# A change to a kernel

A Trainium2 kernel in Tile. Each change is traced through the code before it is run; then its result is given, and at the end why.

## The inputs

From the reference program:

~~~python
D_MODEL = 1024
BATCH = 1
SEQ = 1024
DEPTH = 1
CHUNK = 64
N_MIXERS = 3
N_HEADS = 16
HEAD_DIM = D_MODEL // N_HEADS
Q_BLOCK = 128
SG_CHUNK = 128
SG_WIDTH = D_MODEL
SG_GROUPS = 8
SG_GROUP_DIM = SG_WIDTH // SG_GROUPS
CONV_WIDTH = 31
D_FF = 4 * D_MODEL
N_A = (DEPTH + 2) // N_MIXERS
N_B = (DEPTH + 1) // N_MIXERS
N_C = DEPTH // N_MIXERS
EPS = 1e-6
D_MIX = D_MODEL
D_POOL = D_MIX // 4
POOL_WINDOWS = (2, 4, 8, 16)
N_POOL_GROUPS = len(POOL_WINDOWS)
POOL_GROUP = D_POOL // N_POOL_GROUPS
D_RWKV = D_MIX - D_POOL
HEAD_SIZE = 64
N_RWKV_HEADS = D_RWKV // HEAD_SIZE
D_DECAY_LORA = 64
D_AAA_LORA = 64
D_GATE_LORA = 128
D_RWKV_IN = 3 * D_RWKV + D_DECAY_LORA + D_AAA_LORA + D_GATE_LORA
D_IN = D_POOL + D_RWKV_IN
N_GROUPS = 4
EXPERTS_PER_GROUP = 8
N_EXPERTS = N_GROUPS * EXPERTS_PER_GROUP
TOP_K = 2
D_EXPERT = D_MODEL // 4
ROW_BLOCK = 128
LN_EPS = 1e-5
LNX_EPS = 64e-5
DEEPNORM_ALPHA = (2.0 * DEPTH) ** 0.25
DEEPNORM_BETA = (8.0 * DEPTH) ** -0.25
def setup_inputs(seed=0):
    out = dict(first_inputs(seed))
    for name, value in second_inputs(seed + 1).items():
        if name != "x":
            out[name + "_2"] = value
    return out
def setup_inputs(seed=0):
    import zlib
    import numpy as np
    out = dict(_drawn_inputs(seed))
    spreads = {}
    factors = {'norm_mix': 4.219,
     'fox_q_norm': 5.695,
     'fox_k_norm': 6.257,
     'a0_2': 4.622,
     'k_k_2': 23.644,
     'k_a_2': 3.193,
     'lnx_b_2': 28.92,
     'ln1_b_2': 3.768,
     'router_group_b_2': 4.998,
     'router_expert_b_2': 7.635,
     'ln2_b_2': 5.52,
     'w_up_2': 4.148,
     'lnx_g_2': 3.401}
    for name, (base, spread) in spreads.items():
        noise = np.random.default_rng([zlib.crc32(name.encode()), seed]).standard_normal(out[name].shape)
        drawn = base * np.exp(spread * noise) if base else spread * noise
        out[name] = __import__('jax').numpy.asarray(drawn.astype(out[name].dtype))
    for name, factor in factors.items():
        out[name] = (out[name] * factor).astype(out[name].dtype)
    return out
~~~

## The kernel

This version passes the check below. Parts that the changes do not touch are left out, as marked.

~~~python
from contextlib import ExitStack, nullcontext
import concourse.bass as bass
import concourse.tile as tile
from concourse import mybir
from concourse.masks import make_identity
F = mybir.dt.float32
R = mybir.dt.float32r
I32 = mybir.dt.int32
AF = mybir.ActivationFunctionType
ALU = mybir.AluOpType
AX = mybir.AxisListType
PSUM = bass.MemoryType.PSUM
DRAM = bass.MemoryType.DRAM
P = 128
T = 1024
D = 1024
KT = 8
# ... lines 18 to 38 left out
        self.ident = self.ident_r.bitcast(F)
# ... lines 40 to 61 left out
    def pool(self, name, bufs, space=bass.MemoryType.SB, side=None):
        return self.tc.tile_pool(name=name, bufs=bufs, space=space, side=side, reuse_waits="tile")
    def uid(self, s):
        self.n += 1
        return f"{s}_{self.n}"
# ... lines 67 to 73 left out
        nc.vector.tensor_tensor(lo, raw, hi.bitcast(F), op=ALU.subtract)
        return hi, lo
    PRODUCT_STEPS = 8
    def product_steps(self, ps, w, f0, xh, xl, halves=(0, 1), rows=(0, 1)):
# ... lines 78 to 86 left out
    def product(self, psum, tag, w, f0, xh, xl, halves=(0, 1)):
        ps = [psum.tile([P, HB], F, tag=tag, name=self.uid(tag)) for _ in halves]
        for _ in self.product_steps(ps, w, f0, xh, xl, halves):
# ... lines 90 to 93 left out
        mm(ps, wh, xh, start=start, stop=False)
        mm(ps, wh, xl, start=False, stop=False)
        mm(ps, wl, xh, start=False, stop=stop)
# ... lines 97 to 102 left out
        nc.vector.tensor_tensor(lo, x, hi.bitcast(F), op=ALU.subtract)
    def columns(self, dst, psum, name, rows):
        return self.turned_columns(dst, psum, name, self.column_rows(rows, self.nc.sync), sum(n for _, n in rows))
    def column_rows(self, rows, queue):
        stage = self.wts.tile([P, P], F, name=self.uid("colrow"), tag="colrow", bufs=1)
        at = 0
# ... lines 109 to 114 left out
        ps = psum.tile([P, HB], F, name=self.uid("colps"), tag="sm")
# ... lines 116 to 140 left out
    ps = psum.tile([P, HB], F, tag="sm", name=K.uid("adps"))
# ... lines 142 to 146 left out
def modulated(K, a, xd):
    nc = K.nc
    hi, lo = K.acts
    with ExitStack() as s:
# ... lines 151 to 155 left out
        xs = xpool.tile([P, KT, T], F, name="xs")
# ... lines 157 to 213 left out
        def applied(c):
            for k in range(4 * c, 4 * c + 4):
                for th in range(2):
                    sl = slice(th * HB, (th + 1) * HB)
                    scale, bias = gs[:, k:k + 1], K.mod[:, k:k + 1]
# ... lines 219 to 224 left out
        K.b_ada = cols[:, 8:56]
        norm_mix, K.norm_mlp = cols[:, 56:64], cols[:, 64:72]
        K.gq = K.first.tile([P, 1], F, name="gq")
        nc.vector.tensor_scalar(K.gq, gains[:, 0:1], 0.125, None, op0=ALU.mult)
        K.gk = gains[:, 1:2]
# ... lines 230 to 233 left out
        K.cact = K.first.tile([P, 8], F, name="cact")
        nc.vector.tensor_tensor(K.cact, cols[:, 0:8], e, op=ALU.mult)
        K.mod = K.first.tile([P, 48], F, name="mod")
# ... lines 237 to 248 left out
    K.first = es.enter_context(K.pool("first", 1))
# ... lines 250 to 260 left out
    def add(self, gen, pace=None, lead=0.0):
# ... lines 262 to 279 left out
        while self.streams and not (until is not None and until in self.marks):
# ... lines 281 to 297 left out
def fox(K, a, h, xd, es):
# ... lines 299 to 302 left out
    K.od = K.dram.tile([KT, P, T], F, name="od")
# ... lines 304 to 306 left out
    with ExitStack() as s:
# ... lines 308 to 340 left out
        nc.scalar.activation(fe, fe, AF.Exp, scale=-1.0)
# ... lines 342 to 344 left out
        on = pool.tile([NH, T], F, name="fone", tag="vl", bufs=2)
        nc.vector.memset(on, 1.0)
        nc.vector.tensor_tensor_scan(fz, on, fe, 0.0, op0=ALU.mult, op1=ALU.add)
        nc.vector.tensor_copy(nfr, fz)
        nc.vector.tensor_tensor(fe, fz, nfr.bitcast(F), op=ALU.subtract)
# ... lines 350 to 354 left out
        of = lambda i: ep if i < 2 else cp
# ... lines 356 to 369 left out
        half = [slice(th * HB, (th + 1) * HB) for th in range(2)]
        def projections():
            for p in range(8):
                for j in (1, 0, 2):
                    ps = [pj.tile([P, HB], F, tag="pj", name=K.uid("pj")) for _ in range(2)]
                    it = K.product_steps(ps, w, j * D + p * P, hh, hl)
                    for g in range(K.PRODUCT_STEPS):
                        before = {1: ("values", p - 1, 0), 0: ("values", p - 1, 1), 2: ("operands", p, 1)}[j]
                        yield dict(cost=1.3, need=(before,) if g == 5 and before[1] >= 0 else ())
# ... lines 379 to 381 left out
                        if g in (5, 7):
                            th = (g - 5) // 2
                            nc.scalar.activation(raws[j, p][:, half[th]], ps[th], AF.Copy)
# ... lines 385 to 387 left out
        def norms():
            for p in range(8):
                for j in (1, 0):
                    yield dict(need=(("raw", j, p, 1),))
                    raw = raws[j, p]
                    for th in range(2):
                        sq = pool.tile([P, HB], F, tag="sq", name=K.uid("sq"), bufs=1)
                        sl = pool.tile([P, HB], R, tag="sql", name=K.uid("sql"), bufs=1)
                        nc.scalar.activation(sq, raw[:, half[th]], AF.Square)
                        sh = pool.tile([P, HB], R, tag="sqh", name=K.uid("sqh"), bufs=1)
                        nc.vector.tensor_copy(sh, sq)
                        nc.gpsimd.tensor_tensor(sl, sq, sh.bitcast(F), op=ALU.subtract)
# ... lines 400 to 403 left out
                        row = pool.tile([2, HB], F, tag="row", name=K.uid("row"), bufs=1)
                        nc.scalar.activation(row, ps[:2], AF.Copy)
# ... lines 406 to 413 left out
                    rr = pool.tile([8, HB], R, tag="sqh", name=K.uid("irb"), bufs=1)
# ... lines 415 to 427 left out
        def operands(j, p, raw, e, th):
# ... lines 429 to 432 left out
            bl, bh = (slice(0, 64), slice(64, 128)) if j == 0 else (slice(64, 128), slice(0, 64))
            nc.scalar.activation(A[0:64, sl], src, AF.Copy)
            nc.scalar.activation(B[bh, sl], src, AF.Copy)
            if e == 0:
                own = A[0:64, sl]
            elif j == 0:
                own = B[bh, sl]
            else:
                own = hr[64:128].bitcast(R)
                nc.scalar.activation(own, src, AF.Copy)
            nc.vector.tensor_tensor(B[bl, sl], src, own.bitcast(F), op=ALU.subtract)
        def values():
            for p in range(8):
                for th in range(2):
                    old = ("att", 2 * p - 3)
                    yield dict(cost=0.5, need=(("raw", 2, p, th),) + ((old,) if old[1] >= 0 else ()), after=0.92, bank="sm", hold=1.6)
# ... lines 449 to 455 left out
                    for j in range(4):
                        nc.tensor.transpose(pst[:, j * P:(j + 1) * P], vt[:, th * HB + j * P:th * HB + (j + 1) * P], K.ident)
                    pv4 = pst.rearrange("p (j e d) -> p j e d", j=4, e=2)
                    nc.scalar.activation(vh[:, th * 4:th * 4 + 4, :, 0:64], pv4, AF.Copy)
                    nc.vector.tensor_tensor(vl[:, th * 4:th * 4 + 4], pv4, vh[:, th * 4:th * 4 + 4, :, 0:64].bitcast(F), op=ALU.subtract)
                    W.mark(("values", p, th))
        def maxima():
            for hd in range(NH):
# ... lines 464 to 485 left out
                nc.tensor.transpose(psm[:KT, :P], mm, K.ident)
# ... lines 487 to 491 left out
        def attention():
            late = []
            def scores(hd, th, st):
                i = hd % NB
                t0 = max(st * P, th * HB)
                wd = (th + 1) * HB - t0
                ps = sc.tile([P, HB], F, tag="sc", name=K.uid("sps"))
                diagonal = st * P >= th * HB
                nc.tensor.matmul(ps[:, :wd], kb[i][:, st * P:(st + 1) * P], qb[i][:, t0:t0 + wd], start=True, stop=False)
                nc.tensor.matmul(ps[:, :wd], ka[i][:, st * P:(st + 1) * P], qa[i][:, t0:t0 + wd], start=False, stop=not diagonal)
# ... lines 502 to 504 left out
                nc.scalar.activation(pe[:, :wd], ps[:, :wd], AF.Exp, bias=nlo[:, st, hd:hd + 1])
# ... lines 506 to 508 left out
                eng = nc.vector if st % 3 == 1 else nc.gpsimd
                eng.tensor_tensor(pl[:, :wd], pe[:, :wd], ph[:, :wd].bitcast(F), op=ALU.subtract)
                late.append((hd, th, st, ph, pl, t0 - th * HB, wd))
            def weighted():
                hd, th, st, ph, pl, o0, wd = late.pop(0)
                vh, vl = vals[hd // 2]
                e, ns = hd % 2, 4 * (th + 1)
                if st == 0:
                    box["po"] = pv.tile([P, HB], F, tag="pv", name=K.uid("pv"))
                po = box["po"]
                nc.tensor.matmul(po[:66, o0:o0 + wd], vh[:, st, e], ph[:, :wd], start=st == 0, stop=False)
                nc.tensor.matmul(po[:64, o0:o0 + wd], vl[:, st, e], ph[:, :wd], start=False, stop=False)
                nc.tensor.matmul(po[:66, o0:o0 + wd], vh[:, st, e], pl[:, :wd], start=False, stop=st == ns - 1)
                if st == ns - 1:
                    finish(hd, th, po)
            def finish(hd, th, po):
# ... lines 525 to 527 left out
                nc.scalar.activation(ot, po[:66], AF.Copy)
# ... lines 529 to 534 left out
                nc.sync.dma_start(rb, rden[hd:hd + 1, sl].to_broadcast([64, HB]))
# ... lines 536 to 551 left out
            for hd, th in turns:
                for st in range(4 * (th + 1)):
                    wd = (th + 1) * HB - max(st * P, th * HB)
                    yield dict(cost=wd / 470, need=(("max", hd), ("values", hd // 2, 1)), after=7.22)
                    scores(hd, th, st)
                    if len(late) > LAG:
                        weighted()
            for _ in range(LAG):
# ... lines 560 to 570 left out
        def parts_of_o():
            for p, t0, t1 in [(p, 0, 2) for p in range(7)] + [(7, 0, 1), (7, 1, 2)]:
                yield dict(need=(("o", p, t1 - 1),), after=10.0, gap=1.0)
                sl = slice(t0 * HB, t1 * HB)
# ... lines 575 to 579 left out
        def outs():
            def weights(g, j):
                return [K.weight(wblock(a["fox_w_out"][0], 4 * j, 4, (2 * g + n) * P, P), 4, P) for n in range(2)]
            def steps(ps, wts, j, n, th, qs):
                for q in qs:
# ... lines 585 to 589 left out
            for g in range(4):
                wts = weights(g, 0)
                for n in range(2):
                    for th in range(2):
                        ps = pj.tile([P, HB], F, tag="pj", name=K.uid("fo"))
                        yield from steps(ps, wts, 0, n, th, range(4))
                        yield dict(need=("gate", "x1"))
                        added(ps, 2 * g + n, half[th])
            for th in range(2):
                sl = half[th]
                total = pool.tile([P, HB], F, tag="adacc", name=K.uid("sumsq"), bufs=1)
                for g in range(4):
                    ps = [pj.tile([P, HB], F, tag="pj", name=K.uid("fo")) for _ in range(2)]
                    wts = weights(g, 1)
                    for n, qs in [(n, qs) for qs in ((0, 1, 2), (3,)) for n in range(2)] if (g, th) == (0, 0) else [(0, range(4)), (1, range(4))]:
                        yield from steps(ps[n], wts, 1, n, th, qs)
                        if qs[-1] == 3:
# ... lines 607 to 609 left out
                            sq = total if f == 0 else pool.tile([P, HB], F, tag="sq", name=K.uid("sq"), bufs=1)
                            nc.scalar.activation(sq, x1[f][:, sl], AF.Square)
                            if f > 0:
                                eng = nc.vector if (f, th) == (7, 1) else nc.gpsimd
                                eng.tensor_tensor(total, total, sq, op=ALU.add)
                W.add(second_norm(th, total))
        def second_norm(th, total):
            sl = half[th]
            h_ = pool.tile([P, HB], R, tag="sqh", name=K.uid("sqh"), bufs=1)
# ... lines 619 to 627 left out
            nc.scalar.activation(sd, ps, AF.Sqrt, bias=eps_col, scale=1.0 / D)
            nc.vector.reciprocal(r, sd)
            for k in range(KT):
# ... lines 631 to 637 left out
                else:
                    nc.scalar.activation(t, t, AF.Identity, bias=sh)
                    nc.scalar.activation(hh[k][:, sl], t, AF.Copy)
# ... lines 641 to 649 left out
def mlp(K, a, x, h):
# ... lines 651 to 653 left out
    with ExitStack() as s:
# ... lines 655 to 658 left out
        acc = [pool.tile([P, HB], F, tag="adacc", name=K.uid("adacc"), bufs=2) for _ in range(2)]
        for b in range(8):
            uh = [pool.tile([P, T], R, tag="uh", name=K.uid("uh")) for _ in range(4)]
            ul = [pool.tile([P, T], R, tag="ul", name=K.uid("ul")) for _ in range(4)]
            if b == 1:
                second_columns(K, a, sm)
            for halves in ((0,), (1,)) if b == 0 else ((0, 1),):
                for j in range(4):
                    for th, ps in zip(halves, K.product(pin, "pin", w1, (b * 4 + j) * P, hh, hl, halves)):
                        sl = slice(th * HB, (th + 1) * HB)
# ... lines 669 to 673 left out
                    if halves == (1,):
                        for k in range(4 * (j % 2), 4 * (j % 2) + 4):
                            ada_load(K, a, 5, j // 2, k, acc[j // 2], pool)
            for f in range(8):
# ... lines 678 to 680 left out
                for th in range(2):
                    sl = slice(th * HB, (th + 1) * HB)
# ... lines 683 to 687 left out
def rsqrt(K, pool, x, n, tag):
# ... lines 689 to 694 left out
    for _ in range(3):
# ... lines 696 to 709 left out
def parts(K, pool, x, tag, low, eng=None):
# ... lines 711 to 713 left out
    (eng or K.nc.gpsimd).tensor_tensor(l, x, h.bitcast(F), op=ALU.subtract)
    return h, l
def inv_root(K, pool, psum, sq, scale, bias, g):
    nc = K.nc
    ps = psum.tile([P, HB], F, tag="sm" + g, name=K.uid("irs"))
    if g:
        nc.tensor.matmul(ps[:2], K.bones.bitcast(F), sq, start=True, stop=True)
    else:
        sh, sl = parts(K, pool, sq, "sqh", "ta")
        nc.tensor.matmul(ps[:2], K.bones, sh, start=True, stop=False)
        nc.tensor.matmul(ps[:2], K.bones, sl, start=False, stop=True)
    row = pool.tile([2, HB], F, tag="sq" + g, name=K.uid("irow"), bufs=1)
    nc.scalar.activation(row, ps[:2], AF.Copy)
    c = pool.tile([P, 8], F, tag="irc" + g, name=K.uid("irc"), bufs=2)
    nc.sync.dma_start(c, row.rearrange("e (c n) -> e c n", n=8))
    if bias is None:
        nc.vector.tensor_scalar(c, c, scale, None, op0=ALU.max)
    else:
        nc.vector.tensor_scalar(c, c, scale, bias, op0=ALU.mult, op1=ALU.add)
# ... lines 733 to 736 left out
    rr = pool.tile([4, HB], R, tag="sq" + g + "h", name=K.uid("irb"), bufs=1)
# ... lines 738 to 740 left out
    nc.tensor.matmul(pb, K.sel, rr, start=True, stop=True)
    return pb
def inv_root_soon(K, pool, psum, sq, scale, bias):
    nc = K.nc
    ps = psum.tile([P, HB], F, tag="smd", name=K.uid("irs"))
    for b in range(4):
        nc.tensor.matmul(ps[:, 2 * b:2 * b + 2], sq[:, b * P:(b + 1) * P], K.bones.bitcast(F), start=True, stop=True)
    c = pool.tile([P, 8], F, tag="ircd", name=K.uid("irc"), bufs=2)
    nc.vector.tensor_scalar(c, ps[:, 0:8], scale, bias, op0=ALU.mult, op1=ALU.add)
    r = rsqrt(K, pool, c, 8, "irrd")
    pb = psum.tile([P, HB], F, tag="smd", name=K.uid("irbc"))
    for b in range(4):
        for e in range(2):
            nc.tensor.matmul(pb[64 * e:64 * e + 64, b * P:(b + 1) * P], r[:, 2 * b + e:2 * b + e + 1].to_broadcast([P, 64]), K.ident,
# ... lines 755 to 774 left out
    K.cols2 = mu, omu, hw0, ha0, hka, bka, kk_c, rk_c, lg, lb, psc
class Pools:
    def __init__(self, one, *others):
        self.one, self.others = one, others
    def tile(self, shape, dt, tag, **more):
        pool = next((p for p, tags in self.others if tag in tags), self.one)
        return pool.tile(shape, dt, tag=tag, **more)
def second_mix(K, a, x, xpool_exit):
    nc, tc = K.nc, K.tc
    CH, NC = 64, 8
    NP = 6
    EC = 0.6065306597126334
    w = a["w_in_2"][0]
    x2d = K.dram.tile([KT, P, T], F, name="x2d")
    mixd = K.dram.tile([KT, P, T], F, name="mixd")
    hi, lo = K.acts
    for k in range(KT):
        for hf in range(2):
            sl = slice(hf * HB, (hf + 1) * HB)
            K.split(hi[k][:, sl], lo[k][:, sl], x[k][:, sl])
        nc.gpsimd.dma_start(x2d[k], x[k])
    xpool_exit()
    K.late = K.ctx.enter_context(K.pool("late", 1, side="right"))
    tail = K.front.enter_context(K.pool("rw_tail", 1))
    with ExitStack() as s:
# ... lines 800 to 806 stand in the diff
        ch = s.enter_context(K.pool("rw_ch", 1, PSUM))
        ob = s.enter_context(K.pool("rw_o", 1, PSUM))
        mu, omu, hw0, ha0, hka, bka, kk_c, rk_c, lg, lb, psc = K.cols2
        bones, sel = K.bones, K.sel
        bb = cst.tile([P, P], R, name="bb")
        b0 = pool.tile([P, P], F, tag="NT", name="bb0")
        nc.vector.memset(b0, 0.0)
        nc.vector.memset(b0[0:64, 0:64], 1.0)
        nc.vector.memset(b0[64:128, 64:128], 1.0)
        nc.vector.tensor_copy(bb, b0)
        mask = cst.tile([P, 2, CH], F, name="cmask")
        nc.vector.memset(mask, 1.0)
        for q in range(2):
            for v in range(2):
                m = mask[64 * q:64 * q + 64, v]
                nc.gpsimd.affine_select(out=m, in_=m, pattern=[[1, CH]], compare_op=ALU.is_gt if v == 0 else ALU.is_ge,
                                        fill=0.0, base=0, channel_multiplier=-1)
        eye = cst.tile([P, CH], F, name="eye")
        for q in range(2):
            nc.vector.tensor_copy(eye[64 * q:64 * q + 64], K.ident[64 * q:64 * q + 64, 64 * q:64 * q + 64])
        reset = cst.tile([P, NC, CH], F, name="reset")
# ... lines 828 to 856 left out
        state = cst.tile([P, CH], F, name="state")
        el = cst.tile([P, NC, CH + 1], F, name="el")
        nc.vector.memset(el[:, :, 0:1], 1.0)
        CS = 4 * (16 * CH + 16)
        bd = K.dram.tile([2, NC, CS], F, name="bd")
        invd = [K.dram.tile([2, NC, CS], F, name=f"invd{i}") for i in range(2)]
        zero = pool.tile([P, 2 * NC * CS // P], F, tag="N", name="zero")
# ... lines 864 to 866 left out
        def diag(d, e):
            v = d[e]
            return bass.AP(tensor=v.tensor, offset=v.offset, ap=[[16 * CH + 16, 4 * NC], [CH, 16], [1, 16]])
        def by_rows(d, e):
            return d[e, :, 0:CH * CH].rearrange("c (s t) -> s c t", t=CH)
        def project(f0):
            return K.product(pj, "pj", w, f0, hi, lo)
        def shifted(ft, out):
            for hf, ps in enumerate(project(256 + ft * P)):
                z = out(hf)
                nc.scalar.activation(z, ps, AF.Copy, scale=omu[:, ft:ft + 1])
                nc.vector.scalar_tensor_tensor(z[:, 1:], ps[:, :HB - 1], mu[:, ft:ft + 1], z[:, 1:], op0=ALU.mult, op1=ALU.add)
                if hf == 1:
# ... lines 880 to 882 left out
        def chunked(t_):
            return t_.rearrange("p (c t) -> p c t", c=NC)
        za = cst.tile([P, T], F, name="za")
        shifted(18, lambda hf: za[:, hf * HB:(hf + 1) * HB])
        nc.scalar.activation(za[0:64], za[0:64], AF.Tanh)
        zg = cst.tile([P, T], F, name="zg")
        shifted(19, lambda hf: zg[:, hf * HB:(hf + 1) * HB])
        nc.scalar.activation(zg, zg, AF.Tanh, scale=0.5)
        nc.vector.tensor_scalar(zg, zg, 0.5, 0.5, op0=ALU.mult, op1=ALU.add)
        for j in range(2):
            for hf, ps in enumerate(project(j * P)):
                pb = pool.tile([P, HB + 16], F, tag="Em", name=K.uid("pb"))
                s2 = pool.tile([P, HB + 16], F, tag="N", name=K.uid("pbs"))
                nc.vector.tensor_copy(pb[:, :16], phist[:, j])
                nc.scalar.activation(pb[:, 16:], ps, AF.Copy)
# ... lines 898 to 901 left out
                steps = ((2, 64, 128),) if j == 0 else ((2, 0, 128), (4, 0, 128), (8, 64, 128))
                win = {0: s2, 64: s2}
                cur = s2
                for n_, (sh, p0, p1) in enumerate(steps):
                    nx = pool.tile([P, HB + 16], F, tag=("NT", "N")[n_ % 2], name=K.uid("pbs"))
# ... lines 907 to 912 left out
                for q in (0, 64):
                    r = slice(q, q + 64)
                    nc.vector.scalar_tensor_tensor(df[r], win[q][r, 16:], icol[r, j], pb[r, 16:], op0=ALU.mult, op1=ALU.subtract)
                    if hf == 0:
# ... lines 917 to 920 left out
                po = pool.tile([P, HB], F, tag="y", name=K.uid("yo"))
                nc.scalar.activation(po, pm, AF.Copy, scale=psc[:, j:j + 1])
                nc.sync.dma_start(mixd[j, :, hf * HB:(hf + 1) * HB], po)
        routing_setup(K, pool)
        def removal_key(p, k):
            c1 = slice(p, p + 1)
            sq = pool.tile([P, HB], F, tag="sq", name=K.uid("sq"))
            nc.scalar.activation(sq, k, AF.Square, scale=kk_c[:, c1])
            pb = inv_root(K, pool, sm, sq, 1e-24, None, "")
            kk = pool.tile([P, HB], F, tag="kk", name=K.uid("kk"), bufs=2)
            nc.vector.scalar_tensor_tensor(kk, k, kk_c[:, c1], pb, op0=ALU.mult, op1=ALU.mult)
            return kk
        def unit(p, hf, r, k, v, kk):
            t0 = hf * HB
            tsl = slice(t0, t0 + HB)
            fs = slice(p * P, (p + 1) * P)
            c1 = slice(p, p + 1)
            ps = sm.tile([P, HB], F, tag="sm", name=K.uid("pw"))
            nc.tensor.matmul(ps, wau[0:64, fs], za[0:64, tsl], start=True, stop=True)
            lw = pool.tile([P, HB], F, tag="lw", name=K.uid("lw"))
            nc.scalar.activation(lw, ps, AF.Tanh, bias=hw0[:, c1], scale=0.5)
            nc.vector.tensor_scalar(lw, lw, 1.0, -0.5 * EC, op0=ALU.add, op1=ALU.mult)
            L = pool.tile([P, HB], F, tag="L", name=K.uid("L"))
            nc.vector.tensor_tensor_scan(L, reset.rearrange("p c t -> p (c t)"), lw, 0.0, op0=ALU.mult, op1=ALU.add)
            nc.scalar.activation(el[:, :, 1:], chunked(L), AF.Exp)
            en = L
            nc.scalar.activation(en, L, AF.Exp, scale=-1.0)
            lam = pool.tile([P, NC], F, tag="lam", name=K.uid("lam"), bufs=3)
            nc.vector.tensor_copy(lam, el[:, :, CH])
            ps = sm.tile([P, HB], F, tag="sm", name=K.uid("pa"))
            nc.tensor.matmul(ps, wau[64:128, fs], za[64:128, tsl], start=True, stop=True)
            ta = pool.tile([P, HB], F, tag="ta", name=K.uid("ta"))
            nc.scalar.activation(ta, ps, AF.Tanh, bias=ha0[:, c1], scale=0.5)
# ... lines 954 to 960 stand in the diff
            nc.vector.scalar_tensor_tensor(ta, ta, 1.0, kk, op0=ALU.add, op1=ALU.mult)
            for e in range(2):
                q = slice(64 * e, 64 * e + 64)
                nc.vector.scalar_tensor_tensor(bk[q, :, e], chunked(ta[q]), 0.5, chunked(en[q]), op0=ALU.mult, op1=ALU.mult)
                nc.vector.tensor_tensor(bk[q, :, 1 - e], chunked(kn[q]), chunked(en[q]), op=ALU.mult)
            nc.vector.scalar_tensor_tensor(kn, r, rk_c[:, c1], kn, op0=ALU.mult, op1=ALU.mult)
            bh, bl = parts(K, pool, kn, "boh", "ta")
            ps = sm.tile([P, HB], F, tag="sm", name=K.uid("pbo"))
            nc.tensor.matmul(ps, bb, bh, start=True, stop=False)
            nc.tensor.matmul(ps, bb, bl, start=False, stop=True)
# ... lines 971 to 984 stand in the diff
            for g in range(2):
                ps = st.tile([P, 4, P], F, tag="st", name=K.uid("tps"))
                for c in range(4):
                    nc.tensor.transpose(ps[:, c], bk[:, 4 * g + c].rearrange("p a t -> p (a t)"), K.ident)
                nc.scalar.activation(tk[:, 4 * g:4 * g + 4].rearrange("p c e t -> p c (e t)"), ps, AF.Copy)
            UV = [pool.tile([P, NC, CH], F, tag=f"UV{e}", name=K.uid("UV"), bufs=2) for e in range(2)]
            ps = st.tile([P, NC, CH], F, tag="st", name=K.uid("vps"))
            halves = [(slice(64 * e, 64 * e + 64), slice(64 - 64 * e, 128 - 64 * e)) for e in range(2)]
            for c in range(NC):
                for q, o in halves:
# ... lines 995 to 1000 stand in the diff
                nc.sync.dma_start(Bi[32 * e:32 * e + 32], diag(bd, e))
            Ti = pool.tile([64, 16, 16], F, tag="Ti", name=K.uid("Ti"))
            tmp = pool.tile([64, 8, 8, 8], F, tag="Tm", name=K.uid("Tm"))
            M = pool.tile([64, 8, 8], F, tag="TM", name=K.uid("TM"))
            nc.vector.memset(Ti, 0.0)
            nc.vector.memset(Ti.rearrange("p a b -> p (a b)")[:, 0:256:17], 1.0)
            def two(x, r0, r1, c0, c1):
                v = x[:, 0:8, 0:8]
                v = bass.AP(tensor=v.tensor, offset=v.offset, ap=[v.ap[0], [8 * 16 + 8, 2], v.ap[1], v.ap[2]])
                return v[:, :, r0:r1, c0:c1]
            for t in range(1, 8):
                m = tmp.rearrange("p a b c -> p (a b) c")[:, 0:2 * t, 0:t].rearrange("p (v c) s -> p v c s", v=2)
                nc.vector.tensor_tensor(m, two(Ti, 0, t, 0, t).rearrange("p v s c -> p v c s"),
                                        two(Bi, 0, t, t, t + 1).rearrange("p v s o -> p v o s").to_broadcast([64, 2, t, t]), op=ALU.mult)
                nc.vector.tensor_reduce(two(Ti, t, t + 1, 0, t).rearrange("p v o c -> p v (o c)"), m, AX.X, ALU.add)
            full = [64, 8, 8, 8]
            nc.vector.tensor_tensor(tmp, Ti[:, 0:8, 0:8].rearrange("p s c -> p c s").unsqueeze(1).to_broadcast(full),
                                    Bi[:, 0:8, 8:16].rearrange("p s u -> p u s").unsqueeze(2).to_broadcast(full), op=ALU.mult)
            nc.vector.tensor_reduce(M, tmp, AX.X, ALU.add)
            nc.vector.tensor_tensor(tmp, M.rearrange("p u c -> p c u").unsqueeze(1).to_broadcast(full),
                                    Ti[:, 8:16, 8:16].unsqueeze(2).to_broadcast(full), op=ALU.mult)
# ... lines 1022 to 1024 left out
            Dm = pool.tile([P, NC, CH], F, tag="Dm", name=K.uid("Dm"))
            Em = pool.tile([P, NC, CH], F, tag="Em", name=K.uid("Em"))
# ... lines 1027 to 1030 left out
            def prod(name, lhs, rhs):
                ps = st.tile([P, NC, CH], F, tag="pr", name=K.uid(name))
                for c in range(NC):
                    for e in range(2):
                        q = slice(64 * e, 64 * e + 64)
                        nc.tensor.matmul(ps[q, c], lhs(q, c, e), rhs(q, c, e), start=True, stop=True)
                return ps
            def mat(tag):
                return pool.tile([P, NC, CH], F, tag=tag, name=K.uid(tag))
            B = lambda q, c, e: S[q, e, c, 0:CH]
            of = lambda m: (lambda q, c, e: m[q, c])
            NT = mat("NT")
            nc.gpsimd.tensor_tensor(NT, eye.unsqueeze(1).to_broadcast([P, NC, CH]), Dm, op=ALU.subtract)
            ps = prod("pNT", B, of(Dm))
            nc.vector.tensor_tensor(NT, ps, NT, op=ALU.add)
            X = Em
            for n_ in range(3):
                ps = prod("pX", of(NT), of(X))
# ... lines 1049 to 1088 stand in the diff
            ps = sm.tile([P, HB], F, tag="smd", name=K.uid("pmu"))
            nc.tensor.matmul(ps, bb, yh, start=True, stop=False)
            nc.tensor.matmul(ps, bb, yl, start=False, stop=True)
            nc.vector.scalar_tensor_tensor(y, ps, -1.0 / 64, y, op0=ALU.mult, op1=ALU.add)
            sq = pool.tile([P, HB], F, tag="sqd", name=K.uid("sq"))
            nc.scalar.activation(sq, y, AF.Square)
            end = p == NP - 1 and hf == 1
            if end:
                pg = sm.tile([P, HB], F, tag="sm", name=K.uid("pg"))
                nc.tensor.matmul(pg, gup[:, fs], zg[:, tsl], start=True, stop=True)
                pb = inv_root_soon(K, pool, sm, sq, 1.0 / 64, 64e-5)
            else:
                pb = inv_root(K, pool, sm, sq, 1.0 / 64, 64e-5, "d")
            nc.vector.scalar_tensor_tensor(y, y, lg[:, c1], pb, op0=ALU.mult, op1=ALU.mult)
            nc.vector.scalar_tensor_tensor(y, y, lb[:, c1], bv, op0=ALU.add, op1=ALU.add)
# ... lines 1104 to 1107 left out
            if p == NP - 1 and hf == 1:
                return parts(K, pool, y, "sqdh", "sqd", nc.vector)
# ... lines 1110 to 1112 left out
        for p in range(NP):
            z = {}
            for n_, ft in (("zk", 6 + p), ("zr", p), ("zv", 12 + p)):
                def out(hf, n_=n_):
                    z[n_, hf] = pool.tile([P, HB], F, tag=n_, name=K.uid(n_), bufs=2)
                    return z[n_, hf]
                shifted(ft, out)
                if n_ == "zk":
                    kk = [removal_key(p, z["zk", hf]) for hf in range(2)]
            for hf in range(2):
                last = unit(p, hf, z["zr", hf], z["zk", hf], z["zv", hf], kk[hf])
        bufs = {"zk": 2, "zr": 2, "zv": 2, "kk": 2}
        tile = lambda tag: tail.tile([P, HB], F, tag=tag, name=K.uid("o" + tag), bufs=bufs.get(tag, 1))
        vs = [[tile(t) for t in two] for two in (("zk", "zr"), ("zv", "kk"), ("zk", "zr"), ("zv", "kk"), ("lw", "L"))]
        vs += [None] + vs[:2]
        consts = tile("N")
        aident = consts[:, HB - P:]
        nc.vector.tensor_scalar(aident, K.ident, 2.0 ** 0.25, None, op0=ALU.mult)
        output_weights(K, a)
        for tt in range(KT // 2):
            output_part(K, pj, "pj", x2d, mixd, aident, tt, vs[tt], lambda c, ps: nc.scalar.activation(vs[tt][c], ps, AF.Copy))
    gains = [[tile(t) for t in two] for two in (("ta", "boh"), ("sq", "sqh"))]
    return output_mix(K, a, x2d, mixd, last, vs, aident, consts, gains)
def output_weights(K, a):
    wh, wl = K.acts
    for k in range(KT):
        for c in range(2):
            sl = slice(c * HB, (c + 1) * HB)
# ... lines 1141 to 1143 left out
def output_part(K, psum, tag, x2d, mixd, aident, tt, xs, use, last=()):
    nc = K.nc
    wh, wl = K.acts
    tsl = slice(tt * P, (tt + 1) * P)
# ... lines 1148 to 1152 left out
    for c in range(2):
        sl = slice(c * HB, (c + 1) * HB)
        xk = xs[c].rearrange("p (k t) -> p k t", k=4)
        nc.sync.dma_start(xk, x2d[4 * c:4 * c + 4, :, tsl].rearrange("k p t -> p k t"))
        ps = psum.tile([P, HB], F, tag=tag, name=K.uid("opart"))
        for k, (mh, ml) in enumerate(m):
# ... lines 1159 to 1163 left out
def output_mix(K, a, x2d, mixd, last, vs, aident, m, gains):
    nc = K.nc
    ex = Experts(K, a)
    with ExitStack() as s:
# ... lines 1168 to 1181 left out
        nc.sync.dma_start(rb[:, 0:4], a["router_group_b_2"].to_broadcast([P, 4]))
        nc.sync.dma_start(rb[:, 4:36], a["router_expert_b_2"].to_broadcast([P, 32]))
        for n, to in zip(("ln1_g_2", "ln1_b_2"), gains):
            for c in range(2):
                nc.sync.dma_start(to[c], a[n][:, c * HB:(c + 1) * HB].to_broadcast([P, HB]))
        gain, bias = gains
        for n_, tt in enumerate((4, 0, 1, 2, 3, 5, 6, 7)):
            tsl = slice(tt * P, (tt + 1) * P)
            v = vs[tt]
            at = slice(tt % 4 * P, (tt % 4 + 1) * P)
            mh, ml = (x[:, at] for x in last[tt // 4])
            stats = pool.tile([P, 2, 6], F, tag="lns", name=K.uid("lns"), bufs=2)
            if tt < KT // 2:
                src = v
                for c in range(2):
                    sl = slice(c * HB, (c + 1) * HB)
# ... lines 1198 to 1208 left out
            mean, scale, shift = normalize(K, pool, stats, tt < KT // 2)
            for c in range(2):
                sl = slice(c * HB, (c + 1) * HB)
                if tt < KT // 2:
                    nc.scalar.activation(v[c], v[c], AF.Identity, bias=shift, scale=scale)
                    nc.vector.tensor_tensor(v[c], v[c], gain[c], op=ALU.mult)
                    nc.vector.tensor_tensor(v[c], v[c], bias[c], op=ALU.add)
                else:
                    nc.vector.scalar_tensor_tensor(v[c], src[c], mean, gain[c], op0=ALU.subtract, op1=ALU.mult)
                    nc.vector.scalar_tensor_tensor(v[c], v[c], scale, bias[c], op0=ALU.mult, op1=ALU.add)
# ... lines 1219 to 1222 left out
            for g in range(2):
                pt = ht.tile([P, 4, P], F, tag="ht", name=K.uid("ht"))
                for q in range(4):
                    nc.tensor.transpose(pt[:, q], v[g][:, q * P:(q + 1) * P], K.ident)
                h_ = pool.tile([P, 4, P], F, tag=f"h{g}", name=K.uid("hT"), bufs=1)
                nc.scalar.activation(h_, pt, AF.Copy)
# ... lines 1229 to 1245 left out
def routing_setup(K, pool):
    nc = K.nc
    c = K.late
    K.hd = K.dram.tile([T + P, D], F, name="hd")
    K.acc = K.dram.tile([T + P, D], F, name="acc")
    K.logits = c.tile([P, KT, 36], F, name="logits")
    K.assign = c.tile([P, 4 + KT + 1, 32], R, name="assign")
    nc.vector.tensor_scalar(K.assign[:, 4], K.ones[:, 0:32], 0.0, None, op0=ALU.mult)
    u = pool.tile([P, P], F, tag="N", name="before0")
    nc.vector.memset(u, 1.0)
    nc.gpsimd.affine_select(out=u, in_=u, pattern=[[1, P]], compare_op=ALU.is_gt, fill=0.0, base=0, channel_multiplier=-1)
    K.before = c.tile([P, P], R, name="before")
    nc.vector.tensor_copy(K.before, u)
    K.rev = c.tile([P, 8], F, name="rev")
    nc.gpsimd.iota(K.rev, pattern=[[-1, 8]], base=8, channel_multiplier=0, allow_small_or_imprecise_dtypes=True)
    K.iota = c.tile([P, P], F, name="iota")
    nc.gpsimd.iota(K.iota, pattern=[[1, P]], base=0, channel_multiplier=0, allow_small_or_imprecise_dtypes=True)
    K.spare = c.tile([P, 1], F, name="spare")
    nc.gpsimd.iota(K.spare, pattern=[[0, 1]], base=T + 1, channel_multiplier=1, allow_small_or_imprecise_dtypes=True)
    K.slots = c.tile([P, 32, 2], F, name="slots")
    K.sent = c.tile([P, KT, 2, 3], F, name="sent")
    fill = pool.tile([P, HB], F, tag="NT", name="fill")
# ... lines 1268 to 1271 left out
def route(K, pool, psum, t0, t1, tag, tags):
# ... lines 1273 to 1276 left out
    at = [0]
# ... lines 1278 to 1289 left out
    def wide(ap, k):
        return ap.unsqueeze(2).to_broadcast([P, G, k])
    def first_max(x, k):
# ... lines 1293 to 1295 left out
        nc.vector.tensor_tensor(o, x, wide(m, k), op=ALU.is_equal)
        nc.vector.tensor_tensor(o, o, K.rev[:, 8 - k:].unsqueeze(1).to_broadcast([P, G, k]), op=ALU.mult)
        m2 = t(G)
        nc.vector.tensor_reduce(m2, o, AX.X, ALU.max)
        nc.vector.tensor_tensor(o, o, wide(m2, k), op=ALU.is_equal)
# ... lines 1301 to 1304 left out
    nc.vector.tensor_tensor(ge, gl, wide(gm, 4), op=ALU.subtract)
# ... lines 1306 to 1310 left out
    nc.vector.tensor_tensor(em, elg.rearrange("p t (g e) -> p t g e", g=4), og.unsqueeze(3).to_broadcast([P, G, 4, 8]), op=ALU.mult)
# ... lines 1312 to 1328 left out
    for o in (o1, o2):
        a = t(G, 4, 8)
        nc.vector.tensor_tensor(a, og.unsqueeze(3).to_broadcast([P, G, 4, 8]), o.unsqueeze(2).to_broadcast([P, G, 4, 8]), op=ALU.mult)
# ... lines 1332 to 1334 left out
    for j in range(G):
        before = 4 + t0 + j
        nc.vector.tensor_tensor(K.assign[:, before + 1], K.assign[:, before].bitcast(F), new[:, j].bitcast(F), op=ALU.add)
    ps = psum.tile([P, HB], F, tag=tag, name=K.uid("pos"))
    nc.tensor.matmul(ps[:, :G * 32], K.before, new.rearrange("p t e -> p (t e)"), start=True, stop=False)
# ... lines 1340 to 1342 left out
    n = [t(G) for _ in range(2)]
    at_k = t(G, 32)
    for k in range(2):
# ... lines 1346 to 1348 left out
        nc.vector.tensor_tensor(rows, A[k].unsqueeze(3).to_broadcast([P, G, 32, 2]),
                                sent[:, :, k, 0:2].unsqueeze(2).to_broadcast([P, G, 32, 2]), op=ALU.mult)
# ... lines 1351 to 1359 left out
    def places():
        for k in range(2):
            nc.vector.tensor_tensor(at_k, A[k], K.iota[:, 0:32].unsqueeze(1).to_broadcast([P, G, 32]), op=ALU.mult)
# ... lines 1363 to 1369 left out
    nc.vector.tensor_scalar(m, rows, 0.0, K.spare, op0=ALU.is_equal, op1=ALU.mult)
    nc.vector.scalar_tensor_tensor(m, rows, -1.0, m, op0=ALU.add, op1=ALU.add)
    ids = pool.tile([P, n], I32, name=K.uid("ids"))
    K.listed = nc.vector.tensor_copy(ids, m).ins
# ... lines 1374 to 1378 left out
        self.K = K
        self.w = [a[n][0] for n in ("exp_gate_2", "exp_up_2", "exp_down_2")]
        self.pool = K.ctx.enter_context(K.pool("mo_raw", self.RAW, side="right"))
        self.more = None
# ... lines 1383 to 1395 left out
def experts(K, a, ex, out):
    nc, tc = K.nc, K.tc
    with ExitStack() as s:
        cst = s.enter_context(K.pool("mo_c", 1))
        ex.more = s.enter_context(K.pool("mo_more", ex.MORE))
# ... lines 1401 to 1405 left out
        def parts_of(raws, u, on_pool=False, down_on_pool=True):
            h = wp.tile([P, 2048], R, tag="hi", name=K.uid("mhi"))
            l = wp.tile([P, 2048], R, tag="lo", name=K.uid("mlo"))
            for m in range(2):
# ... lines 1410 to 1415 left out
                nc.scalar.activation(view(h), src, AF.Copy)
# ... lines 1417 to 1423 left out
        def turned_rows(xg):
# ... lines 1425 to 1427 left out
            for g in range(2):
                ps = tp.tile([P, 4, P], F, tag="tp", name=K.uid("xtp"))
                for q in range(4):
                    nc.tensor.transpose(ps[:, q], xv[:, 4 * g + q], K.ident)
                nc.scalar.activation(xh[:, 4 * g:4 * g + 4], ps, AF.Copy)
                nc.vector.tensor_tensor(xl[:, 4 * g:4 * g + 4], ps, xh[:, 4 * g:4 * g + 4].bitcast(F), op=ALU.subtract)
            return xh, xl
        def gate_up(x, units):
            xh, xl = x
            ps = gu.tile([P, HB], F, tag="gu", name=K.uid("gu"))
            for u in range(2):
                h, l = units[u]
                for k in range(4):
                    q, sl = 4 * u + k, slice(k * HB, (k + 1) * HB)
# ... lines 1442 to 1451 left out
        def turned_hidden(sg):
            pt = tp.tile([P, 4, P], F, tag="tp", name=K.uid("htp"))
            sv = sg.rearrange("s (p k) -> s k p", k=2)
            for q in range(2):
                nc.tensor.transpose(pt[:, q], sv[:, q], K.ident)
            hh = pool.tile([P, 2, P], R, tag="hh", name=K.uid("hh"))
            hl = pool.tile([P, 2, P], R, tag="hl", name=K.uid("hl"))
            nc.scalar.activation(hh, pt[:, 0:2], AF.Copy)
            nc.vector.tensor_tensor(hl, pt[:, 0:2], hh.bitcast(F), op=ALU.subtract)
            return hh, hl
        def down(hid, unit, tok, wgt):
# ... lines 1463 to 1465 left out
            for f in range(2):
                ps = yp.tile([P, HB], F, tag="y", name=K.uid("yps"))
                for q in range(2):
                    sl = slice(q * D + f * HB, q * D + (f + 1) * HB)
# ... lines 1470 to 1472 left out
                nc.scalar.activation(y[:, f * HB:(f + 1) * HB], ps, AF.Copy, scale=wgt)
# ... lines 1474 to 1519 left out
        for n, tag in (("ln2_g_2", "xh"), ("ln2_b_2", "xl")):
            gains.append(pool.tile([P, D], F, tag=tag, name=n))
            nc.sync.dma_start(gains[-1], a[n].to_broadcast([P, D]))
# ... lines 1523 to 1525 left out
        v = [ex.pool.tile([P, 2048], F, tag="raw", name=K.uid("v"))[:, :D] for _ in range(KT - 1)]
# ... lines 1527 to 1532 left out
        for n0, n1 in ((0, 1), (1, 3), (3, 5), (5, 6), (6, 8)):
# ... lines 1534 to 1547 left out
            for tt in range(n0, n1):
                scale = r_[:, tt - n0:tt - n0 + 1]
# ... lines 1550 to 1562 left out
    ps = psum.tile([P, HB], F, tag="tp", name="cnt")
# ... lines 1564 to 1592 left out
    row = cst.tile([1, 64], I32, name="ov_row")
    nc.sync.dma_start(row, rd.rearrange("(o j) v -> o (j v)", o=1))
    places = cst.tile([P, P], F, name="ov_places")
    nc.vector.tensor_scalar(places, K.iota, 32.0, None, op0=ALU.mult)
# ... lines 1597 to 1601 left out
        ps = psum.tile([P, HB], F, tag="tp", name="ov_list")
        here = cst.tile([P, P], F, name="ov_here")
        nc.vector.tensor_scalar(here, places, base.bitcast(F), None, op0=ALU.add)
# ... lines 1605 to 1610 left out
        one = lambda w: w[bass.ds(e, 1)].rearrange("o r f -> (o r) f")
# ... lines 1612 to 1618 left out
        K = Core(ctx, tc)
# ... lines 1620 to 1638 left out
~~~

## The check

Each version is built for the chip and then run in the instruction-level simulator with its race detector on. The run must end, and the outputs must be finite and agree with the reference within bounds. A version can fail by a data race, a semaphore race, a deadlock, NaN or inf, wrong values, a read of memory that it has not written, or a refusal by the build. The simulator fills memory that was never written with NaN and refuses most reads of bytes that still belong to an earlier tile. Tile gives a tile its slot at its first write; tiles of one tag take their slots in the order in which the code first writes them, while other ready work may be reordered; a deadlock over slots is found when the kernel is built.

## Change 1, to the kernel above

~~~diff
--- before.py
+++ after.py
@@ -800,7 +800,7 @@
         cst = s.enter_context(K.pool("rw_c", 1))
         rest = s.enter_context(K.pool("rw", 1))
         wide = s.enter_context(K.pool("rw_ar", 1, side="right"))
-        pool = Pools(rest, (tail, ("zk", "zr", "zv", "kk", "lw", "L", "ta", "boh", "sq", "sqh", "N", "sqd", "sqdh")), (wide, ("ar", "bk")))
+        pool = Pools(rest, (tail, ("zk", "zr", "zv", "kk", "lw", "L", "ta", "boh", "sq", "sqh", "N", "sqd", "sqdh")), (wide, ("ar", "bk", "ax")))
         pj = s.enter_context(K.pool("rw_pj", 2, PSUM))
         sm = s.enter_context(K.pool("rw_sm", 1, PSUM))
         st = s.enter_context(K.pool("rw_st", 1, PSUM))
@@ -954,7 +954,7 @@
             kn = pool.tile([P, HB], F, tag="lw", name=K.uid("kn"))
             nc.scalar.activation(kn, ta, AF.Identity, bias=bka[:, c1], scale=hka[:, c1])
             nc.vector.tensor_tensor(kn, kn, k, op=ALU.mult)
-            ar = pool.tile([P, NC, 2, CH], F, tag="ar", name=K.uid("ar"), bufs=3)
+            ar = pool.tile([P, NC, 2, CH], F, tag="ar", name=K.uid("ar"), bufs=2)
             bk = pool.tile([P, NC, 2, CH], F, tag="bk", name=K.uid("bk"), bufs=1)
             nc.vector.scalar_tensor_tensor(ar[:, :, 0], chunked(kk), -1.0, el[:, :, 0:CH], op0=ALU.mult, op1=ALU.mult)
             nc.vector.tensor_tensor(ar[:, :, 1], chunked(r), el[:, :, 1:], op=ALU.mult)
@@ -971,14 +971,13 @@
             bv = pool.tile([P, HB], F, tag="bv", name=K.uid("bv"), bufs=3)
             nc.vector.tensor_tensor(bv, ps, v, op=ALU.mult)
             S = pool.tile([P, 2, NC, P], F, tag="S", name=K.uid("S"), bufs=2)
-            for g in range(2):
-                two_ps = [st.tile([P, 4, P], F, tag=t_, name=K.uid("sps")) for t_ in ("st", "pr")]
-                for c in range(4):
-                    for e, ps in enumerate(two_ps):
-                        q = slice(64 * e, 64 * e + 64)
+            for e in range(2):
+                q = slice(64 * e, 64 * e + 64)
+                for g in range(2):
+                    ps = st.tile([P, 4, P], F, tag=("st", "pr")[g], name=K.uid("sps"))
+                    for c in range(4):
                         nc.tensor.matmul(ps[:, c], bk[q, 4 * g + c].rearrange("p a t -> p (a t)"),
                                          ar[q, 4 * g + c].rearrange("p a t -> p (a t)"), start=True, stop=True)
-                for e, ps in enumerate(two_ps):
                     nc.vector.tensor_tensor(S[:, e, 4 * g:4 * g + 4], ps,
                                             mask.rearrange("p v t -> p (v t)").unsqueeze(1).to_broadcast([P, 4, P]), op=ALU.mult)
             tk = pool.tile([P, NC, 2, CH], F, tag="tk", name=K.uid("tk"), bufs=2)
@@ -995,6 +994,17 @@
                     nc.tensor.matmul(ps[o, c], v[q, c * CH:(c + 1) * CH], K.ident[q, q], start=True, stop=True)
             for e, (q, o) in enumerate(halves):
                 nc.scalar.activation(UV[e][o], ps[o], AF.Copy)
+            av = pool.tile([P, NC, 2, CH], F, tag="ax", name=K.uid("av"))
+            for g in range(2):
+                ps = st.tile([P, 4, 2, CH], F, tag=("st", "pr")[g], name=K.uid("axp"))
+                for c in range(4):
+                    for q, _ in halves:
+                        nc.tensor.matmul(ps[q, c, 0], ar[q, 4 * g + c, 0], K.ident[q, q], start=True, stop=True)
+                for c in range(4):
+                    for e, (q, o) in enumerate(halves):
+                        nc.tensor.matmul(ps[q, c, 1], S[o, e, 4 * g + c, 0:CH], UV[e][o, 4 * g + c], start=True, stop=True)
+                nc.scalar.activation(av[:, 4 * g:4 * g + 4], ps, AF.Copy)
+            nc.scalar.activation(ar[:, :, 0], eye.unsqueeze(1).to_broadcast([P, NC, CH]), AF.Copy)
             Bi = pool.tile([64, 16, 16], F, tag="Bi", name=K.uid("Bi"))
             for e in range(2):
                 nc.sync.dma_start(by_rows(bd, e), S[64 * e:64 * e + 64, e, :, 0:CH])
@@ -1049,40 +1059,47 @@
                 X = mat("Dm") if n_ < 2 else mat("Y")
                 nc.vector.tensor_tensor(X, ps, Em, op=ALU.add)
             Y = X
+            Wm = mat("NT")
+            for g in range(2):
+                ps = st.tile([P, 4, 2, CH], F, tag=("st", "pr")[g], name=K.uid("wzp"))
+                for c in range(4):
+                    for q, _ in halves:
+                        nc.tensor.matmul(ps[q, c].rearrange("p a t -> p (a t)"), Y[q, 4 * g + c],
+                                         av[q, 4 * g + c].rearrange("p a t -> p (a t)"), start=True, stop=True)
+                nc.scalar.activation(Wm[:, 4 * g:4 * g + 4], ps[:, :, 0], AF.Copy)
+                for e, (q, _) in enumerate(halves):
+                    nc.scalar.activation(UV[e][q, 4 * g:4 * g + 4], ps[q, :, 1], AF.Copy)
+            GR = pool.tile([P, NC, 2, CH], F, tag="ax", name=K.uid("GR"))
+            for g in range(2):
+                ps = st.tile([P, 4, 2, CH], F, tag=("st", "pr")[g], name=K.uid("grp"))
+                for c in range(4):
+                    for e, (q, _) in enumerate(halves):
+                        nc.tensor.matmul(ps[q, c, 0], Wm[q, 4 * g + c], tk[q, 4 * g + c, e], start=True, stop=True)
+                for c in range(4):
+                    for e, (q, _) in enumerate(halves):
+                        nc.tensor.matmul(ps[q, c, 1], Wm[q, 4 * g + c], S[q, e, 4 * g + c, CH:], start=True, stop=True)
+                nc.vector.tensor_tensor(GR[:, 4 * g:4 * g + 4], ps, ar[:, 4 * g:4 * g + 4], op=ALU.add)
+            pc = ch.tile([P, NC, CH], F, tag="ch", name=K.uid("ch"))
             po = ob.tile([P, NC, CH], F, tag="ob", name=K.uid("ob"))
-            qs = [slice(0, 64), slice(64, 128)]
-            for e in range(2):
-                nc.scalar.activation(S[qs[e], e, :, 0:CH], ar[qs[e], :, 0], AF.Copy)
-                if hf == 0:
-                    nc.vector.memset(UV[e][qs[e], 0], 0.0)
-                else:
-                    nc.vector.tensor_copy(UV[e][qs[e], 0], state[qs[e]])
+            fresh = lambda c: c == 0 and hf == 0
+            steps = range(NC if hf == 0 else NC - 1)
+            for c in steps:
+                for e, (q, _) in enumerate(halves):
+                    nc.tensor.matmul(pc[q, c], tk[:, c, e], UV[e][:, c], start=True, stop=fresh(c))
             for c in range(NC):
-                pc = ch.tile([P, 3, CH], F, tag="ch", name=K.uid("ch"))
-                for e in range(2):
-                    nc.tensor.matmul(pc[qs[e], 0], S[:, e, c, 0:CH], UV[e][:, c], start=True, stop=True)
-                for e in range(2):
-                    nc.tensor.matmul(po[qs[e], c], UV[e][qs[e], c], ar[qs[e], c, 1], start=True, stop=False)
-                keep = c < NC - 1 or hf == 0
-                xs = pool.tile([P, CH], F, tag="xs", name=K.uid("xs"), bufs=2)
-                nc.scalar.activation(xs, pc[:, 0], AF.Copy)
-                for e in range(2):
-                    nc.tensor.matmul(pc[qs[e], 1], Y[qs[e], c], xs[qs[e]], start=True, stop=True)
-                if keep:
-                    for e in range(2):
-                        nc.tensor.matmul(pc[qs[e], 2], K.ident[qs[e], qs[e]], UV[e][qs[e], c], start=True, stop=False)
-                for e in range(2):
-                    nc.scalar.activation(UV[e][qs[e], c], pc[qs[e], 1], AF.Copy)
-                if keep:
-                    for e in range(2):
-                        nc.tensor.matmul(pc[qs[e], 2], tk[:, c, e], UV[e][:, c], start=False, stop=True)
-                for e in range(2):
-                    nc.tensor.matmul(po[qs[e], c], UV[e][:, c], S[:, e, c, CH:], start=False, stop=True)
-                if c < NC - 1:
-                    for e in range(2):
-                        nc.scalar.activation(UV[e][qs[e], c + 1], pc[qs[e], 2], AF.Copy, scale=lam[qs[e], c:c + 1])
-                elif keep:
-                    nc.vector.tensor_scalar(state, pc[:, 2], lam[:, c:c + 1], None, op0=ALU.mult)
+                for e, (q, _) in enumerate(halves):
+                    nc.tensor.matmul(po[q, c], UV[e][:, c], S[:, e, c, CH:], start=True, stop=fresh(c))
+            ST = pool.tile([P, NC - 1, CH], F, tag="ST", name=K.uid("ST"))
+            before = lambda q, c: ST[q, c - 1] if c else state[q]
+            for c in steps:
+                if not fresh(c):
+                    for q, _ in halves:
+                        nc.tensor.matmul(pc[q, c], GR[q, c, 0], before(q, c), start=False, stop=True)
+                nc.scalar.activation(ST[:, c] if c < NC - 1 else state, pc[:, c], AF.Copy, scale=lam[:, c:c + 1])
+            for c in range(NC):
+                if not fresh(c):
+                    for q, _ in halves:
+                        nc.tensor.matmul(po[q, c], before(q, c), GR[q, c, 1], start=False, stop=True)
             y = pool.tile([P, HB], F, tag="y", name=K.uid("y"))
             nc.scalar.activation(y, po.rearrange("p c t -> p (c t)"), AF.Copy)
             yh, yl = parts(K, pool, y, "sqdh", "sqd")
~~~

### Trace

**Step 1. The hunks in order.**
- Hunk 1: tag `ax` joins the SBUF pool `wide`.
- Hunk 2: `ar` goes from 3 slots to 2.
- Hunk 3: the score loop becomes `e` outer, `g` inner, with one PSUM tile per (e, g) on tags `st`, `pr`.
- Hunk 4: new `av` (tag `ax`), PSUM tiles `axp` on `st`/`pr`; `ar[:, :, 0]` is overwritten with `eye`.
- Hunk 5: new `Wm` (tag `NT`), `GR` (tag `ax`), `ST` (new tag). `pc` becomes one `[P, NC, CH]` tile. The sequential chunk loop is replaced by four matmul loops over `pc` and `po`, and `xs` is removed.

**Step 2. Space.** Per partition: `ar` is 8·2·64·4 = 4096 bytes, one slot less; `ax` adds 4096; `ST` adds 7·64·4 = 1792; `xs` frees 2·256. Net growth is 1280 bytes. The SBUF total cannot be formed from the printed lines. In PSUM, `pc` is 8·64·4 = 2048 bytes, one bank, and the old `[P, 3, CH]` was padded to one bank. Banks: `pj` 2, `sm`, `smd`, `st`, `pr`, `ch`, `ob` = 8, no growth.

**Step 3. Hunk 3.** The trips are (e=0, g=0) `st`, (0,1) `pr`, (1,0) `st`, (1,1) `pr`. Each tile gets four matmuls with `start=True, stop=True` into `ps[:, c]`, 128 columns each, all from rows `q`, then one VectorE read into `S[:, e, 4g:4g+4]`. No matmul adds, so cleared bits do no harm. All of `S` is written. The read of each tile precedes the next tile of its tag in the code, so the single slot frees in time.

**Step 4. Hunk 4, operands.** `ps[q, c, 0]` takes `ar[q, 4g+c, 0]` [64, 64] against `K.ident[q, q]`; both start at the same partition. `ps[q, c, 1]` takes `S[o, e, 4g+c, 0:CH]` and `UV[e][o, 4g+c]`. `UV[e][o]` is written just above by `nc.scalar.activation(UV[e][o], ps[o], AF.Copy)`. Both halves of `ps` are filled for c = 0..3, so the copy into `av` reads only written bytes.

Do different row tiles write one bank? For e=0 the first loop writes partitions 0-63 from rows 0-63, and the second writes partitions 0-63 from rows 64-127, in the same bank. The Trainium skill, PSUM — Partial Sum Buffer, says two TensorE writes from different row tiles into one bank × quadrant collide. The first loop ends with rows 64-127 into partitions 64-127. The second begins with rows 64-127 into partitions 0-63, whose last writer from rows 0-63 is two matmuls back. No printed line puts a wait there. This is a possible bank conflict, left open.

**Step 5. The overwrite of `ar[:, :, 0]`.** Its readers, the score matmuls and the `axp` matmuls, stand earlier in the code on the same tile, so Tile orders the write after them. The later reader is `tensor_tensor(GR[...], ps, ar[...])`, with one PSUM input only, which is legal. It forms I + Wᵀ·tk in slot 0 and r + Wᵀ·S in slot 1.

**Step 6. Slots.** `ax` has one slot: `av` is last read by the `wzp` matmuls, `GR` is first written after them. The next unit's `av` waits for the last `po` matmul reading `GR`, which needs nothing from that unit. `Wm = mat("NT")` waits for `NT`, last read by `prod("pX", of(NT), of(X))`, which produces `Y` beforehand. `ar` with 2 slots is last read at the `GR` sum of its own unit. No cycle forms.

**Step 7. `UV` and `state`.** The memset and copy of `UV[e][qs[e], 0]` are removed. `UV[e][q, 4g:4g+4]` is now written from `ps[q, :, 1]` for g = 0, 1, so all 128 partitions and 8 chunks are written before `UV[e][:, c]` is read. With hf=0, `fresh(0)` skips both reads of `state`; c=7 writes it. With hf=1, `steps` is 0..6, `state` is read at c=0 and not written. `ST[:, 0..6]` is written for both halves before `before(q, c)` reads `ST[q, c-1]`. No unwritten read here.

**Step 8. Accumulation in `pc`.** The first loop issues `matmul(pc[q, c], tk[:, c, e], UV[e][:, c], start=True, ...)` for every c. All chunks lie in one bank, chunk c at bytes 256c to 256c+255. That PSUM page states that a starting matmul clears the written-bits of the whole 2 KiB bank on the quadrants it writes, and that a later matmul without start overwrites where the bit is clear. It also states that matmuls start and complete in program order.

For hf=0, e=0, partitions 0-63:
- c=0: bits cleared, columns 0-63 set.
- c=1: bank cleared again, columns 64-127 set, chunk 0 bits gone.
- c=4: only columns 256-319 set.
- c=7: only columns 448-511 set.

The second loop at c=0 is fresh, so `ST[:, 0]` is read from intact data and is right. At c=1, `matmul(pc[q, 1], GR[q, 1, 0], ST[q, 0], start=False, stop=True)` finds clear bits and overwrites. The term from `tk` and `UV` is lost, so `ST[:, 1]` is wrong. The same holds for c=2..6. Only c=7 adds, onto a wrong `ST[q, 6]`, so `state` is wrong too. For hf=1 only c=6 adds.

If the second loop's matmuls were scheduled earlier, the picture is the same in kind: the one for c=1 waits on the ScalarE copy to `ST[:, 0]`, while the starting matmuls need only `UV` and `tk`.

**Step 9. Accumulation in `po`.** The removed code opened and closed the group for chunk c before chunk c+1 started. The new code starts all eight first, leaving bits set only on columns 448-511. The last loop then overwrites chunks 1..6 for hf=0 and 0..6 for hf=1 with `before(q, c)ᵀ·GR[q, c, 1]`, dropping `UVᵀ·S`. Every byte of `po` has been written by a matmul, so `y` is finite. That is 384 of 512 tokens in the first half and 448 in the second losing their within-chunk term, in all six head pairs.

**Step 10. Other row-tile pairs.** In `pc` and `po` the full 128-row matmuls are followed by 64-row ones on the same partitions. In `pc` the 64-row matmul waits on a ScalarE write of `ST` or follows many matmuls later. In `wzp` and `grp`, rows `q` always write partitions `q`, so the quadrants are disjoint. ScalarE reads of `pc[:, c]` beside TensorE writes of chunk c+1 are serialised by Tile's same-bank tracking and by the `ST` dependency.

**Step 11. Weighing.** The row-tile pair of step 4 is a possible bank conflict, met earlier in the program but dependent on timing. Whether the builder objects to several open groups in one bank cannot be read from the printed lines, and the Trainium skill, PSUM — Partial Sum Buffer, describes this mistake as giving wrong numbers with no error. The lost partial sums of steps 8 and 9 follow from the printed flags, and the simulator follows the written-bits. `y` is then normalised with a 64e-5 bias, which keeps it finite, and feeds the output mix for most tokens. The forecast is finite but wrong values.

Verdict before the run: it gives wrong values (chance of passing: 5 in 100).

### Result

The version failed with a data race.

~~~text
PsumBankConflict: PSUM bank conflict (core 0): PE WRITE(axp_2878_13785) and the earlier PE WRITE(axp_2878_13785) both use PSUM bank 4, partitions 0-31, and nothing orders them: the earlier instruction is PE instruction #6928 and engine PE is only synchronized with PE instructions through #6914. PSUM collision: two Tensor Engine matmuls from different row tiles (stationary operands at SBUF partitions 0 and 64, tiling mode 64x64) write the same PSUM bank quadrant (partitions 0-63 and 0-63) without ordering. The PE array runs different row tiles of one tiling mode concurrently; on trn2 this is NRT error 1004 (PSUM_COLLISION) at 4 or more fp32 columns per matmul and silently wrong sums at 1-2 columns.
Prior Instruction I-13792 :  PE Matmult out=[dt.float32@axp_2878_13785_set+384:[[512, 64], [1, 64]]] in=[dt.float32@ident_r_87_set:[[128, 64], [1, 64]], dt.float32@ar_2860_13706_set+384:[[1024, 64], [1, 64]]] start_tensor_calc=True stop_tensor_calc=True tile_size=(64, 64) tile_position=(0, 0) 
Current Instruction I-13794 :  PE Matmult out=[dt.float32@axp_2878_13785_set+64:[[512, 64], [1, 64]]] in=[dt.float32@UV_2874_13763_set+32768:[[512, 64], [1, 64]], dt.float32@S_2866_13725_set+131072:[[2048, 64], [1, 64]]] start_tensor_calc=True stop_tensor_calc=True tile_size=(64, 64) tile_position=(64, 0) 
~~~

## Why change 1 failed

Another version passed the same check. Against the failing version:

~~~diff
--- before.py
+++ after.py
@@ -995,15 +995,16 @@
             for e, (q, o) in enumerate(halves):
                 nc.scalar.activation(UV[e][o], ps[o], AF.Copy)
             av = pool.tile([P, NC, 2, CH], F, tag="ax", name=K.uid("av"))
-            for g in range(2):
-                ps = st.tile([P, 4, 2, CH], F, tag=("st", "pr")[g], name=K.uid("axp"))
-                for c in range(4):
-                    for q, _ in halves:
-                        nc.tensor.matmul(ps[q, c, 0], ar[q, 4 * g + c, 0], K.ident[q, q], start=True, stop=True)
-                for c in range(4):
-                    for e, (q, o) in enumerate(halves):
-                        nc.tensor.matmul(ps[q, c, 1], S[o, e, 4 * g + c, 0:CH], UV[e][o, 4 * g + c], start=True, stop=True)
-                nc.scalar.activation(av[:, 4 * g:4 * g + 4], ps, AF.Copy)
+            ps = st.tile([P, NC, CH], F, tag="st", name=K.uid("atp"))
+            for c in range(NC):
+                for q, _ in halves:
+                    nc.tensor.matmul(ps[q, c], ar[q, c, 0], K.ident[q, q], start=True, stop=True)
+            nc.scalar.activation(av[:, :, 0], ps, AF.Copy)
+            ps = st.tile([P, NC, CH], F, tag="pr", name=K.uid("xvp"))
+            for c in range(NC):
+                for e, (q, o) in enumerate(halves):
+                    nc.tensor.matmul(ps[q, c], S[o, e, c, 0:CH], UV[e][o, c], start=True, stop=True)
+            nc.scalar.activation(av[:, :, 1], ps, AF.Copy)
             nc.scalar.activation(ar[:, :, 0], eye.unsqueeze(1).to_broadcast([P, NC, CH]), AF.Copy)
             Bi = pool.tile([64, 16, 16], F, tag="Bi", name=K.uid("Bi"))
             for e in range(2):
@@ -1079,27 +1080,34 @@
                     for e, (q, _) in enumerate(halves):
                         nc.tensor.matmul(ps[q, c, 1], Wm[q, 4 * g + c], S[q, e, 4 * g + c, CH:], start=True, stop=True)
                 nc.vector.tensor_tensor(GR[:, 4 * g:4 * g + 4], ps, ar[:, 4 * g:4 * g + 4], op=ALU.add)
-            pc = ch.tile([P, NC, CH], F, tag="ch", name=K.uid("ch"))
             po = ob.tile([P, NC, CH], F, tag="ob", name=K.uid("ob"))
             fresh = lambda c: c == 0 and hf == 0
             steps = range(NC if hf == 0 else NC - 1)
+            ps = st.tile([P, NC, CH], F, tag="st", name=K.uid("hps"))
             for c in steps:
                 for e, (q, _) in enumerate(halves):
-                    nc.tensor.matmul(pc[q, c], tk[:, c, e], UV[e][:, c], start=True, stop=fresh(c))
+                    nc.tensor.matmul(ps[q, c], tk[:, c, e], UV[e][:, c], start=True, stop=True)
+            H = mat("Y")
+            n = len(steps)
+            nc.vector.tensor_tensor(H[:, 0:n], ps[:, 0:n], lam[:, 0:n].unsqueeze(2).to_broadcast([P, n, CH]), op=ALU.mult)
             for c in range(NC):
                 for e, (q, _) in enumerate(halves):
-                    nc.tensor.matmul(po[q, c], UV[e][:, c], S[:, e, c, CH:], start=True, stop=fresh(c))
+                    nc.tensor.matmul(po[q, c], UV[e][:, c], S[:, e, c, CH:], start=c == 0, stop=False)
             ST = pool.tile([P, NC - 1, CH], F, tag="ST", name=K.uid("ST"))
             before = lambda q, c: ST[q, c - 1] if c else state[q]
+            pc = ch.tile([P, NC, CH], F, tag="ch", name=K.uid("ch"))
             for c in steps:
-                if not fresh(c):
+                after = ST[:, c] if c < NC - 1 else state
+                if fresh(c):
+                    nc.vector.tensor_copy(after, H[:, c])
+                else:
                     for q, _ in halves:
-                        nc.tensor.matmul(pc[q, c], GR[q, c, 0], before(q, c), start=False, stop=True)
-                nc.scalar.activation(ST[:, c] if c < NC - 1 else state, pc[:, c], AF.Copy, scale=lam[:, c:c + 1])
+                        nc.tensor.matmul(pc[q, c], GR[q, c, 0], before(q, c), start=True, stop=True)
+                    nc.vector.scalar_tensor_tensor(after, pc[:, c], lam[:, c:c + 1], H[:, c], op0=ALU.mult, op1=ALU.add)
             for c in range(NC):
                 if not fresh(c):
                     for q, _ in halves:
-                        nc.tensor.matmul(po[q, c], before(q, c), GR[q, c, 1], start=False, stop=True)
+                        nc.tensor.matmul(po[q, c], before(q, c), GR[q, c, 1], start=False, stop=c == NC - 1)
             y = pool.tile([P, HB], F, tag="y", name=K.uid("y"))
             nc.scalar.activation(y, po.rearrange("p c t -> p (c t)"), AF.Copy)
             yh, yl = parts(K, pool, y, "sqdh", "sqd")
~~~

The pair lies in `axp` at g=0. I-13792 is `matmul(ps[q, c, 0], ar[q, 4 * g + c, 0], K.ident[q, q])` with c=3 (offset 384 = 3·128), array rows 0-63. I-13794 is `matmul(ps[q, c, 1], S[o, e, ...], UV[e][o, ...])` with c=0, e=0: output offset 64, operands at partition 64 (131072/2048, 32768/512). Both write partitions 0-63 of bank 4, and no wait separates them.

The rule, from the message and the Trainium skill, PSUM — Partial Sum Buffer: different row tiles of one tiling mode must not write one bank × quadrant unordered, and program order on TensorE is not enough. At 64 columns both give error 1004, so a chip would likely be harmed (not run).

The original's crossed matmul, `ps[o, c]` in `vps`, was safe because each quadrant received only one row tile.

The repair cures it: `atp` on `st` holds rows `q` into partitions `q`, `xvp` on `pr` holds rows `o` into partitions `q`, so within each tile each quadrant sees one row tile.

The lost sums in `pc` and `po` were not reached by the run. The passing version lacks them: `po` uses `start=c == 0`, and `pc` holds single matmuls with `H` added on VectorE.

The trace in hindsight. Step 4 found the exact pair, "whose last writer from rows 0-63 is two matmuls back", and ended "This is a possible bank conflict, left open." Step 11 then ranked it as "dependent on timing". That assumed the race detector needs an overlap in time. It reports any such pair that nothing orders.

The code showed the order missing on every schedule: the two loops over `c` write one tile with no read of `ps` between them, and no operand of the second loop depends on the first. The pair also comes before `pc` and `po`, so it ranked first.

Step 10's "or follows many matmuls later" is no ordering either; those 128-row and 64-row matmuls likely escape the rule by differing in tiling mode. The counts of steps 2, 8 and 9 (1280 bytes, 384 and 448 tokens) recount correctly; that fault is not run. Step 5's "r + Wᵀ·S in slot 1" is inexact, since `ar[:, :, 1]` holds `r` times `el[:, :, 1:]`; this had no bearing on the result.

To carry over. When a change packs the outputs of 64-row matmuls into one PSUM tile, list for each quadrant of the bank the start partition of every matmul's operands. Two different starts in one tiling mode, with nothing that orders the two matmuls, are a certain bank conflict for the checker, and it is met before any wrong value.
